# A change to a kernel

A Trainium2 kernel in raw Bass for eight cores. Each change is traced through the code before it is run; then its result is given, and at the end why.

## The inputs

From the reference program:

~~~python
D_MODEL = 1024
BATCH = 8
SEQ = 2048
DEPTH = 2
MIX_WIDTH = D_MODEL // 2
RET_HEADS = 4
RET_V_DIM = MIX_WIDTH // RET_HEADS
RET_QK_DIM = RET_V_DIM // 2
RET_CHUNK = 128
SC_WIDTH = MIX_WIDTH
SC_KERNEL = 3
CF_WIDTH = MIX_WIDTH
CF_KERNEL = 31
N_BRANCH = 3
D_FF = int(round(8 * D_MODEL / 3 / 256)) * 256
FFN_KERNEL = 3
ROPE_BASE = 10000.0
EPS = 1e-6
IN_SIZES = [RET_HEADS * RET_QK_DIM, RET_HEADS * RET_QK_DIM, MIX_WIDTH, MIX_WIDTH,
            SC_WIDTH, SC_WIDTH, SC_WIDTH, CF_WIDTH, CF_WIDTH, N_BRANCH * D_MODEL]
IN_WIDTH = sum(IN_SIZES)
def setup_inputs(seed: int = 0) -> dict:
    key = jax.random.key(seed)
    ks = jax.random.split(key, 20)
    f32 = jnp.float32
    def w(k, shape, fan_in):
        return jax.random.normal(k, shape, f32) * (fan_in ** -0.5)
    def gain(k, shape):
        return 1.0 + 0.02 * jax.random.normal(k, shape, f32)
    def small(k, shape):
        return 0.01 * jax.random.normal(k, shape, f32)
    L = DEPTH
    return {
        "x": jax.random.normal(ks[0], (BATCH, SEQ, D_MODEL), f32),
        "norm_mix_pre": gain(ks[1], (L, D_MODEL)),
        "norm_mix_post": gain(ks[2], (L, D_MODEL)),
        "norm_ffn_pre": gain(ks[3], (L, D_MODEL)),
        "norm_ffn_post": gain(ks[4], (L, D_MODEL)),
        "w_in": w(ks[5], (L, D_MODEL, IN_WIDTH), D_MODEL),
        "w_ret_out": w(ks[6], (L, MIX_WIDTH, D_MODEL), MIX_WIDTH),
        "sc_conv_w": w(ks[7], (L, SC_KERNEL, SC_WIDTH), SC_KERNEL),
        "w_sc_out": w(ks[8], (L, SC_WIDTH, D_MODEL), SC_WIDTH),
        "cf_conv_w": w(ks[9], (L, CF_KERNEL, CF_WIDTH), CF_KERNEL),
        "cf_conv_b": small(ks[10], (L, CF_WIDTH)),
        "cf_ln_g": gain(ks[11], (L, CF_WIDTH)),
        "cf_ln_b": small(ks[12], (L, CF_WIDTH)),
        "w_cf_out": w(ks[13], (L, CF_WIDTH, D_MODEL), CF_WIDTH),
        "w_o": w(ks[14], (L, D_MODEL, D_MODEL), D_MODEL),
        "w_up": w(ks[15], (L, D_MODEL, 2 * D_FF), D_MODEL),
        "ffn_conv_w": w(ks[16], (L, FFN_KERNEL, 2 * D_FF), FFN_KERNEL),
        "w_down": w(ks[17], (L, D_FF, D_MODEL), D_FF),
    }
~~~

## The kernel

This version passes the check below. Parts that the changes do not touch are left out, as marked.

~~~python
import numpy as np
import concourse.bass as bass
import concourse.mybir as mybir
from concourse.bass_utils import run_bass_kernel_spmd
F32 = mybir.dt.float32
BF16 = mybir.dt.bfloat16
AF = mybir.ActivationFunctionType
ALU = mybir.AluOpType
D = 1024
SEQ = 2048
NL = 2
NFF = 22
EPS = 1e-6
RING_B = 32 * 1024
LAG = {"m": 3, "f": 2}
PV_MIXPRE, PV_FFNPRE, PV_SCW, PV_CFW, PV_CFB, PV_LNG, PV_LNB, PV_FGW, PV_FVW = 0, 8, 16, 28, 156, 160, 164, 168, 234
NPV = 300
C_ID, C_DM, C_XI, C_ZS, C_GC, C_DL = 0, 128, 640, 896, 1152, 1154
NCST = 1186
def _blk(w):
# ... lines 21 to 28 stand in the diff
    blocks += [("up%d" % j, 8, 256) for j in range(NFF)]
    blocks += [("wd%d" % c, 2, 1024) for c in range(11)]
    offs = {}
    o = 0
    for name, kc, n in blocks:
        offs[name] = (o, kc, n)
        o += kc * n
# ... lines 36 to 47 stand in the diff
        s = slice(j * 128, (j + 1) * 128)
        parts["sc%d" % j] = np.concatenate([w_in[:, 1536:2048][:, s], w_in[:, 2048:2560][:, s], w_in[:, 2560:3072][:, s]], axis=1)
        parts["cf%d" % j] = np.concatenate([w_in[:, 3072:3584][:, s], w_in[:, 3584:4096][:, s]], axis=1)
    wro = np.asarray(inp["w_ret_out"][l], np.float32)
# ... lines 52 to 68 left out
    blocks, offs, total = weight_blocks()
    out = np.empty((128, total), np.float32)
    for name, kc, n in blocks:
# ... lines 72 to 74 left out
def prep_pv(inp, l):
    pv = np.zeros((128, NPV), np.float32)
# ... lines 77 to 92 left out
def make_consts():
    cst = np.zeros((128, NCST), np.float64)
    cst[:, C_ID:C_ID + 128] = np.eye(128)
    cst[:, C_DL:C_DL + 32] = np.tile(0.5 * np.eye(32), (4, 1))
# ... lines 97 to 105 left out
    for ch in range(2):
        hh = ch * 2 + p // 64
        xi = gam[hh][:, None] ** (np.arange(128)[None, :] + 1.0)
# ... lines 109 to 114 left out
    rope = np.stack([np.cos(ang), sign * np.sin(ang)], axis=0)
    return cst.astype(np.float32), rope.astype(np.float32)
class Sem:
    def __init__(self, nc, name):
        self.name = name
        self.h = nc.alloc_semaphore(name=name)
        self.n = 0
        self.at = {}
    def inc(self, key, by=1):
        self.n += by
        self.at[key] = self.n
        return by
    def note(self, key):
        self.at[key] = self.n
    def count(self, key):
        return self.at.get(key, 0)
class Sketch:
    def wait_ge(self, *a):
        return self
    def then_inc(self, *a):
        return self
# ... lines 136 to 143 left out
    def wait_ge(self, sem, key):
        v = sem.count(key)
        if self.past.get(sem.name, 0) < v:
            self.past[sem.name] = v
            self.e.wait_ge(sem.h, v)
class Banks:
    def __init__(self, first):
        self.first = first
        self.at = {}
# ... lines 153 to 157 left out
    def take(self, key, sem, freed_key, n=1, at=None):
        if at is None:
            if n == 2:
                self.g += self.g % 2
            at = self.g % self.size
            self.g += n
        free = self.freed[at:at + n]
        self.freed[at:at + n] = [(sem, freed_key)] * n
        self.at[key] = at
        return at, (free[0] if n == 1 else free)
def build():
    nc = bass.Bass("TRN2", target_bir_lowering=False, dynamic_dma_scratch_size=16384)
    blocks, offs, WCOLS = weight_blocks()
    x_d = nc.dram_tensor("x", [SEQ, D], F32, kind="ExternalInput").ap()
    wst_d = nc.dram_tensor("wst", [NL, 128, WCOLS], F32, kind="ExternalInput").ap()
    pv_d = nc.dram_tensor("pv", [128, NL, NPV], F32, kind="ExternalInput").ap()
    gbc_d = nc.dram_tensor("gbc", [NL, 4, 128, D], F32, kind="ExternalInput").ap()
    cst_d = nc.dram_tensor("cst", [128, NCST], F32, kind="ExternalInput").ap()
    rope_d = nc.dram_tensor("rope", [2, 128, SEQ], F32, kind="ExternalInput").ap()
    out_d = nc.dram_tensor("out", [SEQ, D], F32, kind="ExternalOutput").ap()
    X = nc.alloc_sbuf_tensor("X", [128, 8, D], F32)
    HT = nc.alloc_sbuf_tensor("HT", [128, 8, 1024], BF16)
    RING = nc.alloc_sbuf_tensor("RING", [128, RING_B // 2], BF16)
    CST = nc.alloc_sbuf_tensor("CST", [128, NCST], F32)
# ... lines 182 to 196 left out
    PS = nc.alloc_psum_tensor("PS", [128, 8, 512], F32)
    ARENA = nc.alloc_sbuf_tensor("arena", [128, 105 * 512], BF16)
    def place(kb, shape, dtype):
        n = int(np.prod(shape))
        o = int(kb * 512)
        a = ARENA[:, o:o + n * (2 if dtype == F32 else 1)]
        if dtype == F32:
            a = a.bitcast(F32)
        if len(shape) == 1:
            return a
        if len(shape) == 2:
            return a.rearrange("p (a b) -> p a b", a=shape[0])
        return a.rearrange("p (a b c) -> p a b c", a=shape[0], b=shape[1])
# ... lines 210 to 216 stand in the diff
    ON, AA = [place(60 + 2 * i, [512], F32) for i in range(2)], [place(64 + i, [512], BF16) for i in range(2)]
    PJ, BJ = [place(66 + 3 * i, [1026], BF16) for i in range(2)], [place(72 + 2 * i, [1024], BF16) for i in range(2)]
    DGS = [place(76 + i, [3, 128], BF16) for i in range(2)]
    G, CB = place(78, [4, 1056], BF16), [place(24 + 2 * j, [1024], BF16) for j in range(4)]
# ... lines 221 to 232 left out
    ident_f = CST[:, C_ID:C_ID + 128]
# ... lines 234 to 237 left out
    block_no = {b: i for i, b in enumerate(stream)}
# ... lines 239 to 247 left out
    def ring(s, name):
        lo, hi = lies[block_no[(s, name)]]
        return RING[:, lo // 2:hi // 2].rearrange("p (k n) -> p k n", n=offs[name][2])
# ... lines 251 to 257 stand in the diff
        ring_in = [Sem(nc, "ring_in%d" % i) for i in range(8)]
        out_sent = [Sem(nc, "out_sent%d" % i) for i in range(8)]
# ... lines 260 to 275 stand in the diff
        def bank(key):
            return PS[:, banks.at[key], :]
        def pair(key):
            b = banks.at[key]
# ... lines 280 to 285 left out
        def tensor_prog(pe):
            def block_ready(s, name):
                i = block_no[(s, name)]
                pe.wait_ge(ring_in[i % 8], i)
            def ht_ready(s, sub, t):
                pe.wait_ge(pre_act, (s, sub, t, "ht"))
            def transposes(s, sub, t, spare=None):
                k = (s, sub, t)
                if spare is None:
                    b, free = banks.take(("tr",) + k, pre_act, k + ("ht",))
                    pe.wait_ge(*free)
                else:
                    banks.at[("tr",) + k] = spare
                pe.wait_ge(pre_dve, k + ("hn",))
                for kc in range(8):
# ... lines 301 to 331 stand in the diff
                block_ready(s, "v")
                ht_ready(s, "m", i)
                b, free = banks.take(("v",) + k, ret_act, k + ("v",))
                pe.wait_ge(*free)
                for kc in range(8):
                    t = pe.e.matmul(PS[:, b, :], lhsT=HT[:, kc, tok], rhs=Wv[:, kc, :], start=kc == 0, stop=kc == 7)
                t.then_inc(ret_mm.h, ret_mm.inc(k + ("v",)))
                block_ready(s, "g")
                b, free = banks.take(("g",) + k, ret_act, k + ("g",))
                pe.wait_ge(*free)
# ... lines 342 to 356 stand in the diff
                    t = pe.e.matmul(bank(("s%d" % (o // 2),) + k)[:, (o % 2) * 128:(o % 2) * 128 + 128],
                                    lhsT=KT[rows, h // 2, tok], rhs=QT[rows, h // 2, tok], start=True, stop=True)
                t.then_inc(ret_mm.h, ret_mm.inc(k + ("s",)))
            def ret_out(s, i):
                l, hf = s % 2, s // 2
                n = hf * 8 + i
                tok = slice(i * 128, (i + 1) * 128)
                k = (s, i)
                for ab in range(2):
                    b, free = banks.take(("o%d" % ab,) + k, ret_act, k + ("on",), at=6 + ab)
                    pe.wait_ge(*free)
                pe.wait_ge(ret_act, k + ("v",))
# ... lines 369 to 381 left out
                if n < 15:
                    b, free = banks.take(("kv",) + k, ret_dve, k + ("rs",))
# ... lines 384 to 389 left out
            def ret_tail(s, i):
                k = (s, i)
                b, free = banks.take(("at",) + k, ret_act, k + ("art",))
                pe.wait_ge(*free)
                pe.wait_ge(ret_dve, k + ("aa",))
                for k4 in range(4):
                    t = pe.e.transpose(out=bank_b(("at",) + k)[:, k4 * 128:(k4 + 1) * 128],
                                       in_=AA[i % 2][:, k4 * 128:(k4 + 1) * 128], identity=IDB[:])
                t.then_inc(ret_mm.h, ret_mm.inc(k + ("at",)))
            def ret(s):
# ... lines 400 to 407 stand in the diff
                            ret_mm.note(("block", block_no[(s, name)]))
                        cf_conv(s, 0)
                    ret_out(s, i)
# ... lines 411 to 417 left out
            def sc_front(s, j):
                W = ring(s, "sc%d" % j)
                block_ready(s, "sc%d" % j)
                for pt in range(2):
                    for c in range(3):
                        key = (s, j, pt, c)
                        b, free = banks.take(("sc",) + key, sc_dve if c == 2 else sc_act, key)
# ... lines 425 to 430 left out
            def sc_tail(s, j):
                for pt in range(2):
                    key = (s, j, pt, "u")
                    b, free = banks.take(("sc",) + key, sc_dve, key)
# ... lines 435 to 447 left out
            def cf_front(s, j, pt):
                W = ring(s, "cf%d" % j)
                block_ready(s, "cf%d" % j)
                for c in range(2):
                    key = (s, j, pt, c)
                    b, free = banks.take(("cf",) + key, cf_dve, (s, j, pt))
                    if c == 1:
                        banks.freed[b] = (cf_act, key)
                    pe.wait_ge(*free)
                    for kc in range(8):
                        t = pe.e.matmul(PS[:, b, :], lhsT=W[:, kc, c * 128:(c + 1) * 128],
                                        rhs=HT[:, kc, pt * 512:(pt + 1) * 512], start=kc == 0, stop=kc == 7)
                    t.then_inc(cf_mm.h, cf_mm.inc(key))
                if pt == 1:
                    cf_mm.note(("block", block_no[(s, "cf%d" % j)]))
            def cf_conv(s, j):
                for pt in range(2):
                    key = (s, j, pt, "u")
                    b, free = banks.take(("cf",) + key, cf_act, (s, j, pt, "csq"))
# ... lines 467 to 474 left out
            def ln(s):
                for what, src in (("m", CB), ("e2", CSQ)):
                    key = (s, what)
                    b, free = banks.take(("ln",) + key, ln_act if what == "m" else ln_dve, (s, "msq") if what == "m" else (s, "var"), 2)
# ... lines 479 to 485 left out
            def merge(s):
                AB = [ART, AST, ACFT]
                for f in range(8):
                    W = ring(s, "gb%d" % f)
# ... lines 490 to 492 left out
                    for pt in range(2):
                        sl = slice(pt * 512, (pt + 1) * 512)
                        for br in range(3):
                            key = (s, f, pt, br)
                            b, free = banks.take(("mg",) + key, mrg_act, key)
# ... lines 498 to 502 left out
                            b, free = banks.take(("my",) + key, mrg_dve, key)
# ... lines 504 to 515 left out
            def wo(s):
                for t in range(8):
                    k = (s, "f", t)
                    pe.wait_ge(mrg_dve, (s, 7, t // 4, 2, "mt"))
                    b, free = banks.take(("y",) + k, post_dve, k + ("t",), 2)
# ... lines 521 to 533 left out
            def up(s):
                def take(j):
                    at = []
                    for gv in range(2):
                        b, free = banks.take(("up", s, j, gv), up_dve, (s, j, gv), 2)
                        for f in free:
                            pe.wait_ge(*f)
                        at.append(b)
                    return at
                def half(at, j, gv, pt):
                    W = ring(s, "up%d" % j)
# ... lines 545 to 551 left out
                at = [take(0), take(1)]
# ... lines 553 to 569 left out
                for j in range(2, NFF):
                    block_ready(s, "up%d" % j)
                    at = take(j)
# ... lines 573 to 575 left out
            def down(s):
                for t in range(8):
                    k = (s + 1, "m", t)
                    b, free = banks.take(("y",) + k, post_dve, k + ("t",), 2)
# ... lines 580 to 582 left out
                    pe.wait_ge(wd_in, (s, 10))
                    for h in range(2):
                        for kc in range(NFF):
                            y = pe.e.matmul(PS[:, b + h, :], lhsT=ACTT[:, kc, t * 128:(t + 1) * 128], rhs=WD[:, kc, h * 512:(h + 1) * 512],
                                            start=kc == 0, stop=kc == NFF - 1)
                    y.then_inc(y_mm.h, y_mm.inc(k))
                    if s + 1 < NS and t >= LAG["f"]:
# ... lines 590 to 599 stand in the diff
                merge(s)
                wo(s)
                up(s)
                down(s)
        def scalar_prog(act):
            def square_y(k):
                t = k[2]
                act.wait_ge(y_mm, k)
                act.wait_ge(post_act, (k[0], k[1], t - 2))
                act.e.activation(out=SQ[k[1]][t % 2], in_=pair(("y",) + k), func=AF.Square, scale=1.0 / 32.0,
                                 accum_out=NRM[:, 0, t:t + 1]).then_inc(post_act.h, post_act.inc(k))
            def square_x(k):
                s, sub, t = k
                if s in (0, 2) and sub == "m":
                    act.wait_ge(x_in[t], s)
# ... lines 615 to 617 left out
                act.e.activation(out=HN[sub][t % 2], in_=X[:, t, :], func=AF.Square, scale=1.0 / 32.0,
                                 accum_out=NRM[:, 2, t:t + 1]).then_inc(pre_act.h, pre_act.inc(k + ("ss",)))
            def evict(k):
                s, sub, t = k
                act.wait_ge(pre_mm, k)
                act.e.activation(out=HT[:, :, t * 128:(t + 1) * 128], in_=bank_w(("tr",) + k).rearrange("p (a b) -> p a b", b=128),
                                 func=AF.Copy).then_inc(pre_act.h, pre_act.inc(k + ("ht",)))
            def boundary(s, sub, lag):
                for t in range(8):
                    square_y((s, sub, t))
                    if s < NS:
                        if t >= 1:
                            square_x((s, sub, t - 1))
                        if t >= lag:
# ... lines 632 to 639 stand in the diff
                act.wait_ge(ret_mm, (s, i - 2, "kv"))
                act.e.activation(out=VB[i % 2], in_=bank(("v",) + k), func=AF.Copy).then_inc(ret_act.h, ret_act.inc(k + ("v",)))
                act.wait_ge(ret_mm, k + ("g",))
                act.wait_ge(ret_dve, (s, i - 2, "aa"))
                act.e.activation(out=SG[i % 2], in_=bank(("g",) + k), func=AF.Silu).then_inc(ret_act.h, ret_act.inc(k + ("g",)))
            def ret_norm(s, i):
# ... lines 646 to 652 left out
                a.then_inc(ret_act.h, ret_act.inc(k + ("on",)))
# ... lines 654 to 669 left out
            def cf_front(s, j, pt):
                key = (s, j, pt, 1)
                act.wait_ge(cf_mm, key)
                if j > 0:
                    act.wait_ge(cf_dve, (s, j - 1, pt))
                act.e.activation(out=SB[pt], in_=bank(("cf",) + key), func=AF.Tanh, scale=0.5).then_inc(cf_act.h, cf_act.inc(key))
# ... lines 676 to 700 left out
            def merge(s):
                for f in range(8):
                    for pt in range(2):
                        for br in range(3):
# ... lines 705 to 707 left out
                            act.e.activation(out=SGM[br], in_=bank(("mg",) + key), func=AF.Tanh, scale=0.5).then_inc(mrg_act.h, mrg_act.inc(key))
            def up(s):
                l, hf = s % 2, s // 2
                for j in range(NFF):
                    for gv, col in ((0, PV_FGW), (1, PV_FVW)):
# ... lines 713 to 717 left out
                        if hf == 0:
                            a = act.e.activation(out=FH[:, l, gv, j, :], in_=pair(("up",) + key)[:, 1022:1024], func=AF.Copy)
                        a.then_inc(up_act.h, up_act.inc(key))
                    act.wait_ge(up_dve, (s, j, 0))
# ... lines 722 to 740 stand in the diff
                cf_conv(s, 1)
                ret_norm(s, 7)
                cf_conv(s, 2)
# ... lines 744 to 756 left out
        def vector_prog(dve):
# ... lines 758 to 764 left out
            def post_add(k):
# ... lines 766 to 768 left out
                dve.e.scalar_tensor_tensor(out=X[:, t, :], in0=PN[sub][t % 2], scalar=NRM[:, 1, t:t + 1], in1=X[:, t, :],
                                           op0=ALU.mult, op1=ALU.add).then_inc(post_dve.h, post_dve.inc(k + ("x",)))
            def pre(k):
                s, sub, t = k
                dve.wait_ge(pre_pool, k)
                dve.wait_ge(gpre_in, (s, sub))
                dve.e.scalar_tensor_tensor(out=HN[sub][t % 2], in0=X[:, t, :], scalar=NRM[:, 3, t:t + 1], in1=GPRE[:],
                                           op0=ALU.mult, op1=ALU.mult).then_inc(pre_dve.h, pre_dve.inc(k + ("hn",)))
            def boundary(s, sub):
                for t in range(8):
                    post_gain((s, sub, t))
                    post_add((s, sub, t))
                    if s < NS and t >= 1:
# ... lines 782 to 811 stand in the diff
                k = (s, i)
                dve.wait_ge(ret_mm, k + ("kt",))
                dve.wait_ge(ret_mm, (s, i - 2, "kv"))
                dve.e.tensor_tensor(out=KZ[i % 2], in0=bank_b(("kt",) + k)[:, 0:256], in1=zsfull, op=ALU.mult
                                    ).then_inc(ret_dve.h, ret_dve.inc(k + ("kz",)))
                dve.wait_ge(ret_mm, k + ("s",))
                dve.wait_ge(ret_mm, (s, i - 2, "o"))
                for ab in range(2):
                    dve.e.tensor_tensor(out=SMK[i % 2][:, ab * 256:(ab + 1) * 256], in0=bank(("s%d" % ab,) + k)[:, 0:256],
                                        in1=dmask[:, ab * 256:(ab + 1) * 256], op=ALU.mult
                                        ).then_inc(ret_dve.h, ret_dve.inc(k + ("sm%d" % ab,)))
            def ret_state(s, i):
                l, hf = s % 2, s // 2
# ... lines 825 to 864 left out
            def sc_front(s, j):
                l, hf = s % 2, s // 2
# ... lines 867 to 876 left out
                for pt in range(2):
                    key = (s, j, pt)
                    dve.wait_ge(sc_mm, key + (2,))
                    dve.wait_ge(sc_act, key + (1,))
# ... lines 881 to 884 left out
            def sc_tail(s, j):
                for pt in range(2):
                    key = (s, j, pt)
                    dve.wait_ge(sc_mm, key + ("u",))
                    dve.wait_ge(sc_act, key + (0,))
                    dve.e.tensor_tensor(out=AST[:, j, pt * 512:(pt + 1) * 512], in0=bank(("sc",) + key + ("u",)),
                                        in1=BJ[j % 2][:, pt * 512:(pt + 1) * 512], op=ALU.mult
                                        ).then_inc(sc_dve.h, sc_dve.inc(key + ("u",)))
# ... lines 893 to 899 stand in the diff
                                            in1=w.unsqueeze(2).to_broadcast([128, 32, 32]), op=ALU.mult)
                t.then_inc(cf_dve.h, cf_dve.inc((s, "wt")))
            def cf_front(s, j, pt):
                l, hf = s % 2, s // 2
                if pt == 0:
                    dve.e.memset(G[:, j, 1054:1056], 0.0)
                    if hf == 0:
                        dve.e.memset(G[:, j, 0:30], 0.0)
                    else:
                        dve.e.tensor_copy(out=G[:, j, 0:30], in_=GH[:, l, j, :])
                key = (s, j, pt)
                dve.wait_ge(cf_mm, key + (0,))
                dve.wait_ge(cf_act, key + (1,))
                dve.e.scalar_tensor_tensor(out=G[:, j, 30 + pt * 512:30 + (pt + 1) * 512], in0=SB[pt], scalar=1.0, in1=bank(("cf",) + key + (0,)),
                                           op0=ALU.add, op1=ALU.mult).then_inc(cf_dve.h, cf_dve.inc(key))
                if pt == 1:
                    dve.wait_ge(cf_dve, (s, j, 1))
                    dve.e.tensor_copy(out=GH[:, l, j, :], in_=G[:, j, 1024:1054]).then_inc(cf_dve.h, cf_dve.inc((s, j, "gh")))
# ... lines 918 to 958 left out
            def up(s):
                l, hf = s % 2, s // 2
# ... lines 961 to 963 left out
                for j in range(NFF):
                    for gv, col in ((0, PV_FGW), (1, PV_FVW)):
# ... lines 966 to 968 left out
                        dve.wait_ge(up_act, key)
                        dve.e.scalar_tensor_tensor(out=acc[:, 1:1024], in0=u[:, 0:1023], scalar=PV[:, l, c + 1:c + 2], in1=acc[:, 1:1024],
                                                   op0=ALU.mult, op1=ALU.add).then_inc(up_dve.h, up_dve.inc(key + (1,)))
# ... lines 972 to 974 left out
                        if hf == 1:
                            v.then_inc(up_dve.h, up_dve.inc(key + (0,)))
                            dve.wait_ge(up_dve, key + (0,))
                            v = dve.e.tensor_tensor(out=acc[:, 0:2], in0=acc[:, 0:2], in1=HC[:, gv, j, :], op=ALU.add)
                        v.then_inc(up_dve.h, up_dve.inc(key))
                up_dve.note(("halos", s))
# ... lines 981 to 1005 stand in the diff
                for j in range(4):
                    if j < 3:
                        sc_front(s, j + 1)
# ... lines 1009 to 1014 left out
        def pool_prog(pool):
            loaded = [0]
# ... lines 1017 to 1031 left out
            def load(i):
                s, name = stream[i]
                o, kc, n = offs[name]
                lo, hi = lies[i]
                if over[i] >= 0:
                    pool.wait_ge(*used(over[i]))
                if i >= 8:
                    pool.wait_ge(*used(i - 8))
                pool.e.dma_start(out=RING[:, lo // 2:hi // 2].rearrange("p (a b) -> p a b", b=512),
                                 in_=wst_d[s % 2, :, o:o + kc * n].rearrange("p (a b) -> p a b", b=512)
                                 ).then_inc(ring_in[i % 8].h, ring_in[i % 8].inc(i, 16))
            def load_after(done):
                while loaded[0] < len(stream) and max(over[loaded[0]], loaded[0] - 8) <= done:
                    load(loaded[0])
                    loaded[0] += 1
            def root(dst, src, n, sem, key, eps=EPS):
                pool.e.tensor_scalar(out=dst, in0=src, scalar1=eps, scalar2=None, op0=ALU.add).then_inc(sem.h, sem.inc(key + ("eps",)))
                pool.wait_ge(sem, key + ("eps",))
                pool.e.tensor_tensor(out=dst, in0=dst, in1=HALF[:, 0:n], op=ALU.pow).then_inc(sem.h, sem.inc(key))
            def root_y(k):
                t = k[2]
                pool.wait_ge(post_act, k)
                root(NRM[:, 1, t:t + 1], NRM[:, 0, t:t + 1], 1, post_pool, k, 4 * EPS if k[1] == "f" else EPS)
            def root_x(k):
                t = k[2]
                pool.wait_ge(pre_act, k + ("ss",))
                root(NRM[:, 3, t:t + 1], NRM[:, 2, t:t + 1], 1, pre_pool, k)
            def boundary(s, sub):
                for t in range(8):
                    root_y((s, sub, t))
                    if s < NS and t >= 1:
                        root_x((s, sub, t - 1))
                if s < NS:
# ... lines 1065 to 1085 stand in the diff
                    pool.wait_ge(ln_dve, (s, "d", j))
                    pool.wait_ge(ln_act, (s, "rstd"))
                    pool.e.tensor_tensor(out=LNT[j % 2], in0=LNT[j % 2], in1=RSTD, op=ALU.mult).then_inc(ln_pool.h, ln_pool.inc((s, j)))
                for f in range(8):
# ... lines 1090 to 1092 left out
                for j in range(NFF):
                    if j > 0:
                        load_after(block_no[(s, "up%d" % (j - 1))])
                    if j % 2 == 1:
                        c = j // 2
                        o = offs["wd%d" % c][0]
                        pool.wait_ge(y_mm, ("block", block_no[(s, "wo1")]))
# ... lines 1100 to 1108 left out
        def sync_prog(sp):
            def x_load(s, t):
                n = s // 2 * 8 + t
                sp.e.dma_start(out=X[:, t, :], in_=x_d[n * 128:(n + 1) * 128, :]).then_inc(x_in[t].h, x_in[t].inc(s, 16))
            def gains(s, sub):
                if sub == "f":
                    sp.e.dma_start(out=GPOST[:], in_=gbc_d[s % 2, 1]).then_inc(gpost_in.h, gpost_in.inc((s, sub), 16))
                    sp.e.dma_start(out=GPRE[:], in_=gbc_d[s % 2, 2]).then_inc(gpre_in.h, gpre_in.inc((s, sub), 16))
                    return
                if s > 0:
                    sp.e.dma_start(out=GPOST[:], in_=gbc_d[(s - 1) % 2, 3]).then_inc(gpost_in.h, gpost_in.inc((s, sub), 16))
                if s < NS:
                    sp.e.dma_start(out=GPRE[:], in_=gbc_d[s % 2, 0]).then_inc(gpre_in.h, gpre_in.inc((s, sub), 16))
            def rope(s, pt):
                c = s // 2 * 1024 + pt * 512
                sp.e.dma_start(out=ROPE[pt], in_=rope_d[:, :, c:c + 512].rearrange("t p n -> p t n")
# ... lines 1125 to 1134 stand in the diff
                sp.wait_ge(pre_dve, (s, "m", 7, "hn"))
                gains(s, "f")
                for j in range(4):
                    sp.wait_ge(cf_dve, (s, j, "gh"))
                    for d in range(4):
                        for c in range(4):
                            sp.e.dma_start(out=SH[j][d * 32:(d + 1) * 32, c, :], in_=G[c * 32:(c + 1) * 32, j, d:d + 1052]
                                           ).then_inc(sh_in[j].h, sh_in[j].inc(s, 16))
                sp.wait_ge(pre_dve, (s, "f", 7, "hn"))
                gains(s + 1, "m")
                if s % 2 == 1:
                    for t in range(8):
                        n = s // 2 * 8 + t
                        sp.wait_ge(post_dve, (s + 1, "m", t, "x"))
# ... lines 1149 to 1182 left out
def kernel(**inputs):
# ... lines 1184 to 1186 left out
    pv = np.ascontiguousarray(np.stack([prep_pv(inputs, l) for l in range(NL)], axis=1))
# ... lines 1188 to 1191 left out
    cst, rope = make_consts()
# ... lines 1193 to 1196 left out
~~~

## The check

Each version is built for the chip and then run in the instruction-level simulator with its race detector on. The run must end, and the outputs must be finite and agree with the reference within bounds. A version can fail by a data race, a semaphore race, a deadlock, NaN or inf, wrong values, a read of memory that it has not written, or a refusal by the build. The simulator fills memory that was never written with NaN and refuses most reads of bytes that still belong to an earlier tile.

## Change 1, to the kernel above

~~~diff
--- before.py
+++ after.py
@@ -21,8 +21,8 @@
     K, n = w.shape
     return np.ascontiguousarray(w.reshape(K // 128, 128, n).transpose(1, 0, 2)).reshape(128, -1)
 def weight_blocks():
-    blocks = [("q", 8, 512), ("k", 8, 512), ("v", 8, 512), ("g", 8, 512)]
-    blocks += [("cf%d" % j, 8, 256) for j in range(4)]
+    blocks = [("k", 8, 256), ("q", 8, 256), ("cf0", 8, 256), ("v", 8, 512), ("g", 8, 512)]
+    blocks += [("cf%d" % j, 8, 256) for j in range(1, 4)]
     blocks += [("sc%d" % j, 8, 384) for j in range(4)]
     blocks += [("gb%d" % f, 1, 4608) for f in range(8)]
     blocks += [("wo0", 8, 512), ("wo1", 8, 512)]
@@ -36,12 +36,9 @@
     return blocks, offs, o
 def prep_layer_stream(inp, l):
     w_in = np.asarray(inp["w_in"][l], dtype=np.float32)
-    perm = np.array([h * 64 + (i + 32) % 64 for h in range(4) for i in range(64)])
-    q = w_in[:, 0:256]
-    k = w_in[:, 256:512]
     parts = {}
-    parts["q"] = np.concatenate([q, q[:, perm]], axis=1)
-    parts["k"] = np.concatenate([k, k[:, perm]], axis=1)
+    parts["q"] = w_in[:, 0:256]
+    parts["k"] = w_in[:, 256:512]
     parts["v"] = w_in[:, 512:1024]
     parts["g"] = w_in[:, 1024:1536]
     for j in range(4):
@@ -210,7 +207,7 @@
     ART, AST, ACFT = place(0, [4, 1024], BF16), place(8, [4, 1024], BF16), place(16, [4, 1024], BF16)
     QT, KT, QXT = place(24, [2, 1024], BF16), place(28, [2, 1024], BF16), place(32, [2, 1024], BF16)
     ROPE = [place(66, [2, 512], F32), place(36, [2, 512], F32)]
-    T1, T2 = [place(40 + 2 * i, [512], F32) for i in range(2)], [place(44 + 2 * i, [512], F32) for i in range(2)]
+    T1, PQ = [place(40 + 4 * i, [2, 512], F32) for i in range(2)], [place(8 + 4 * i, [2, 512], F32) for i in range(2)]
     CX, SB = [place(48 + 2 * i, [512], F32) for i in range(2)], [place(48 + 2 * i, [512], F32) for i in range(2)]
     VB, SG = [place(52 + i, [512], BF16) for i in range(2)], [place(54 + i, [512], BF16) for i in range(2)]
     KZ, SMK = [place(56 + i, [256], BF16) for i in range(2)], [place(58 + i, [512], BF16) for i in range(2)]
@@ -251,7 +248,7 @@
     def before(s, i):
         return (s, i - 1) if i > 0 else (s - 2, 7)
     with nc.cleanup_on_exit():
-        cst_in, pv_in, wd_in = Sem(nc, "cst_in"), Sem(nc, "pv_in"), Sem(nc, "wd_in")
+        id_in, cst_in, pv_in, wd_in = Sem(nc, "id_in"), Sem(nc, "cst_in"), Sem(nc, "pv_in"), Sem(nc, "wd_in")
         gpost_in, gpre_in = Sem(nc, "gpost_in"), Sem(nc, "gpre_in")
         x_in = [Sem(nc, "x_in%d" % i) for i in range(8)]
         rope_in = [Sem(nc, "rope_in%d" % i) for i in range(2)]
@@ -260,16 +257,16 @@
         sh_in = [Sem(nc, "sh_in%d" % i) for i in range(4)]
         pre_mm, qk_mm, ret_mm, sc_mm = Sem(nc, "pre_mm"), Sem(nc, "qk_mm"), Sem(nc, "ret_mm"), Sem(nc, "sc_mm")
         cf_mm, ln_mm, mrg_mm, y_mm, up_mm = Sem(nc, "cf_mm"), Sem(nc, "ln_mm"), Sem(nc, "mrg_mm"), Sem(nc, "y_mm"), Sem(nc, "up_mm")
-        pre_act, ret_act, sc_act, cf_act = Sem(nc, "pre_act"), Sem(nc, "ret_act"), Sem(nc, "sc_act"), Sem(nc, "cf_act")
+        pre_act, qk_act, ret_act, sc_act, cf_act = Sem(nc, "pre_act"), Sem(nc, "qk_act"), Sem(nc, "ret_act"), Sem(nc, "sc_act"), Sem(nc, "cf_act")
         ln_pool, ln_act, mrg_act, post_act, up_act = Sem(nc, "ln_pool"), Sem(nc, "ln_act"), Sem(nc, "mrg_act"), Sem(nc, "post_act"), Sem(nc, "up_act")
         cst_dve = Sem(nc, "cst_dve")
         pre_dve, qk_dve, ret_dve, sc_dve = Sem(nc, "pre_dve"), Sem(nc, "qk_dve"), Sem(nc, "ret_dve"), Sem(nc, "sc_dve")
         cf_dve, ln_dve, mrg_dve, post_dve = Sem(nc, "cf_dve"), Sem(nc, "ln_dve"), Sem(nc, "mrg_dve"), Sem(nc, "post_dve")
         up_dve = Sem(nc, "up_dve")
         pre_pool, post_pool, ret_pool, up_pool = Sem(nc, "pre_pool"), Sem(nc, "post_pool"), Sem(nc, "ret_pool"), Sem(nc, "up_pool")
-        sems = [cst_in, pv_in, wd_in, gpost_in, gpre_in, *x_in, *rope_in, *ring_in, *out_sent, *sh_in,
+        sems = [id_in, cst_in, pv_in, wd_in, gpost_in, gpre_in, *x_in, *rope_in, *ring_in, *out_sent, *sh_in,
                 pre_mm, qk_mm, ret_mm, sc_mm, cf_mm, ln_mm, mrg_mm, y_mm, up_mm,
-                pre_act, ret_act, sc_act, cf_act, ln_act, mrg_act, post_act, up_act,
+                pre_act, qk_act, ret_act, sc_act, cf_act, ln_act, mrg_act, post_act, up_act,
                 cst_dve, pre_dve, qk_dve, ret_dve, sc_dve, cf_dve, ln_dve, mrg_dve, post_dve, up_dve,
                 pre_pool, post_pool, ret_pool, up_pool, ln_pool]
         banks = Banks((cst_in, "none"))
@@ -301,31 +298,22 @@
                     tr = pe.e.transpose(out=bank_w(("tr",) + k)[:, kc * 128:(kc + 1) * 128], in_=HN[sub][t % 2][:, kc * 128:(kc + 1) * 128],
                                         identity=IDB[:])
                 tr.then_inc(pre_mm.h, pre_mm.inc(k))
-            def late_transposes(s, sub, lag):
-                for t in range(8 - lag, 8):
-                    transposes(s, sub, t)
-            def qk(s):
-                for pt in range(2):
-                    for which in ("q", "k"):
-                        W = ring(s, which)
-                        block_ready(s, which)
-                        ht_ready(s, "m", pt * 4 + 3)
-                        for c in range(2):
-                            for half in range(2):
-                                key = (s, which, pt, c, half)
-                                b, free = banks.take(("qk",) + key, qk_dve, key)
-                                pe.wait_ge(*free)
-                                for kc in range(8):
-                                    t = pe.e.matmul(PS[:, b, :], lhsT=W[:, kc, half * 256 + c * 128:half * 256 + (c + 1) * 128],
-                                                    rhs=HT[:, kc, pt * 512:(pt + 1) * 512], start=kc == 0, stop=kc == 7)
-                                t.then_inc(qk_mm.h, qk_mm.inc(key))
-                        if pt == 1:
-                            qk_mm.note(("block", block_no[(s, which)]))
-                    if pt == 0:
-                        late_transposes(s, "m", LAG["f"])
-            def ret_front(s, i):
-                l, hf = s % 2, s // 2
-                n = hf * 8 + i
+            def qk(s, which, pt):
+                W = ring(s, which)
+                block_ready(s, which)
+                ht_ready(s, "m", pt * 4 + 3)
+                key = (s, which, pt)
+                b, free = banks.take(("qk",) + key, qk_dve, key + (1,), 2)
+                for f in free:
+                    pe.wait_ge(*f)
+                for c in range(2):
+                    for kc in range(8):
+                        t = pe.e.matmul(PS[:, b + c, :], lhsT=W[:, kc, c * 128:(c + 1) * 128],
+                                        rhs=HT[:, kc, pt * 512:(pt + 1) * 512], start=kc == 0, stop=kc == 7)
+                t.then_inc(qk_mm.h, qk_mm.inc(key))
+                if pt == 1:
+                    qk_mm.note(("block", block_no[(s, which)]))
+            def ret_vg(s, i):
                 tok = slice(i * 128, (i + 1) * 128)
                 k = (s, i)
                 Wv, Wg = ring(s, "v"), ring(s, "g")
@@ -342,15 +330,19 @@
                 for kc in range(8):
                     t = pe.e.matmul(PS[:, b, :], lhsT=HT[:, kc, tok], rhs=Wg[:, kc, :], start=kc == 0, stop=kc == 7)
                 t.then_inc(ret_mm.h, ret_mm.inc(k + ("g",)))
+            def ret_scores(s, i):
+                tok = slice(i * 128, (i + 1) * 128)
+                k = (s, i)
                 b, free = banks.take(("kt",) + k, ret_dve, k + ("kz",))
                 pe.wait_ge(*free)
-                pe.wait_ge(qk_dve, (s, "rope", "k", i // 4, 1))
+                pe.wait_ge(qk_dve, (s, "rope", "k", i // 4))
                 for c in range(2):
                     t = pe.e.transpose(out=bank_b(("kt",) + k)[:, c * 128:(c + 1) * 128], in_=KT[:, c, tok], identity=IDB[:])
                 t.then_inc(ret_mm.h, ret_mm.inc(k + ("kt",)))
                 for ab in range(2):
                     b, free = banks.take(("s%d" % ab,) + k, ret_dve, k + ("sm%d" % ab,))
                     pe.wait_ge(*free)
+                pe.wait_ge(qk_dve, (s, "rope", "q", i // 4))
                 for h in range(4):
                     o = HS[h]
                     rows = slice((h % 2) * 64, (h % 2) * 64 + 64)
@@ -400,8 +392,14 @@
                 banks.size = 6
                 cf_front(s, 0, 0)
                 for i in range(8):
-                    ret_front(s, i)
-                    if i < 7:
+                    ret_vg(s, i)
+                    if i == 0:
+                        cf_front(s, 0, 1)
+                        qk(s, "k", 1)
+                    ret_scores(s, i)
+                    if i == 0:
+                        qk(s, "q", 1)
+                    elif i < 7:
                         cf_front(s, (i + 1) // 2, (i + 1) % 2)
                     else:
                         for name in ("v", "g"):
@@ -590,10 +588,14 @@
                         transposes(s + 1, "m", t - LAG["f"])
                 y_mm.note(("down", s))
             pe.wait_ge(cst_dve, "idb")
-            for t in range(8 - LAG["f"]):
+            for t in range(4):
                 transposes(0, "m", t)
             for s in range(NS):
-                qk(s)
+                qk(s, "k", 0)
+                transposes(s, "m", 6 if s > 0 else 4)
+                qk(s, "q", 0)
+                for t in range(7 if s > 0 else 5, 8):
+                    transposes(s, "m", t)
                 ret(s)
                 ln(s)
                 sc(s)
@@ -632,8 +634,19 @@
                             evict((s, sub, t - lag))
                 if s < NS:
                     square_x((s, sub, 7))
-                    for t in range(8 - lag, 8):
-                        evict((s, sub, t))
+                    if sub == "f":
+                        for t in range(8 - lag, 8):
+                            evict((s, sub, t))
+            def exchange(s, which, pt):
+                key = (s, which, pt)
+                w = 0 if which == "k" else 1
+                b = banks.at[("qk",) + key]
+                act.wait_ge(qk_mm, key)
+                if pt == 1:
+                    act.wait_ge(qk_dve, (s, "rope", which, 0))
+                for r in range(4):
+                    a = act.e.activation(out=PQ[w][(r ^ 1) * 32:(r ^ 1) * 32 + 32], in_=PS[r * 32:(r + 1) * 32, b:b + 2, :], func=AF.Copy)
+                a.then_inc(qk_act.h, qk_act.inc(key))
             def ret_front(s, i):
                 k = (s, i)
                 act.wait_ge(ret_mm, k + ("v",))
@@ -722,19 +735,28 @@
                     act.e.activation(out=ACC[j % 2][0], in_=ACC[j % 2][0], func=AF.Silu).then_inc(up_act.h, up_act.inc((s, j, "s")))
             for t in range(8):
                 square_x((0, "m", t))
-                if t >= 1:
+                if 1 <= t <= 4:
                     evict((0, "m", t - 1))
-            evict((0, "m", 7))
-            act.wait_ge(pv_in, "pv")
             for s in range(NS):
+                evict((s, "m", 6 if s > 0 else 4))
+                exchange(s, "k", 0)
+                for t in range(7 if s > 0 else 5, 8):
+                    evict((s, "m", t))
+                exchange(s, "q", 0)
+                if s == 0:
+                    act.wait_ge(pv_in, "pv")
                 cf_front(s, 0, 0)
                 for i in range(8):
                     ret_front(s, i)
+                    if i == 0:
+                        cf_front(s, 0, 1)
+                        exchange(s, "k", 1)
+                        exchange(s, "q", 1)
                     if i >= 1:
                         ret_norm(s, i - 1)
-                    if i < 7:
+                    if 1 <= i < 7:
                         cf_front(s, (i + 1) // 2, (i + 1) % 2)
-                    else:
+                    elif i == 7:
                         cf_conv(s, 0)
                     if i >= 1:
                         ret_tail(s, i - 1)
@@ -782,30 +804,31 @@
                         pre((s, sub, t - 1))
                 if s < NS:
                     pre((s, sub, 7))
-            def qk(s):
-                for pt in range(2):
-                    dve.wait_ge(rope_in[pt], s)
-                    rp = ROPE[pt]
-                    for which in ("q", "k"):
-                        dst = QT if which == "q" else KT
-                        for c in range(2):
-                            key = (s, which, pt, c)
-                            dve.wait_ge(qk_mm, key + (0,))
-                            dve.e.tensor_tensor(out=T1[c], in0=bank(("qk",) + key + (0,)), in1=rp[:, 0, :], op=ALU.mult
-                                                ).then_inc(qk_dve.h, qk_dve.inc(key + (0,)))
-                            dve.wait_ge(qk_mm, key + (1,))
-                            dve.e.tensor_tensor(out=T2[c], in0=bank(("qk",) + key + (1,)), in1=rp[:, 1, :], op=ALU.mult
-                                                ).then_inc(qk_dve.h, qk_dve.inc(key + (1,)))
-                            dve.wait_ge(qk_dve, key + (1,))
-                            dve.e.tensor_tensor(out=dst[:, c, pt * 512:(pt + 1) * 512], in0=T1[c], in1=T2[c], op=ALU.add
-                                                ).then_inc(qk_dve.h, qk_dve.inc((s, "rope", which, pt, c)))
-                            if which == "q":
-                                dve.wait_ge(qk_dve, (s, "rope", which, pt, c))
-                                for r4 in range(4):
-                                    cs = slice(pt * 512 + r4 * 128, pt * 512 + (r4 + 1) * 128)
-                                    t = dve.e.tensor_tensor(out=QXT[:, c, cs], in0=QT[:, c, cs],
-                                                            in1=CST[:, C_XI + c * 128:C_XI + (c + 1) * 128], op=ALU.mult)
-                                t.then_inc(qk_dve.h, qk_dve.inc((s, "qx", pt)))
+            def cosine(s, which, pt):
+                key = (s, which, pt)
+                b = banks.at[("qk",) + key]
+                dve.wait_ge(rope_in[pt], s)
+                dve.wait_ge(qk_mm, key)
+                dve.e.tensor_tensor(out=T1[0 if which == "k" else 1], in0=PS[:, b:b + 2, :],
+                                    in1=ROPE[pt][:, 0, :].unsqueeze(1).to_broadcast([128, 2, 512]), op=ALU.mult
+                                    ).then_inc(qk_dve.h, qk_dve.inc(key + (0,)))
+            def sine(s, which, pt):
+                key = (s, which, pt)
+                w, dst = (0, KT) if which == "k" else (1, QT)
+                cols = slice(pt * 512, (pt + 1) * 512)
+                dve.wait_ge(qk_act, key)
+                dve.e.tensor_tensor(out=PQ[w], in0=PQ[w], in1=ROPE[pt][:, 1, :].unsqueeze(1).to_broadcast([128, 2, 512]), op=ALU.mult
+                                    ).then_inc(qk_dve.h, qk_dve.inc(key + (1,)))
+                dve.wait_ge(qk_dve, key + (1,))
+                dve.e.tensor_tensor(out=dst[:, :, cols], in0=T1[w], in1=PQ[w], op=ALU.add
+                                    ).then_inc(qk_dve.h, qk_dve.inc((s, "rope", which, pt)))
+                if which == "q":
+                    dve.wait_ge(qk_dve, (s, "rope", which, pt))
+                    xi = CST[:, C_XI:C_XI + 256].rearrange("p (c n) -> p c n", n=128)
+                    dve.e.tensor_tensor(out=QXT[:, :, cols].rearrange("p c (r n) -> p c r n", n=128),
+                                        in0=QT[:, :, cols].rearrange("p c (r n) -> p c r n", n=128),
+                                        in1=xi.unsqueeze(2).to_broadcast([128, 2, 4, 128]), op=ALU.mult
+                                        ).then_inc(qk_dve.h, qk_dve.inc((s, "qx", pt)))
             def ret_front(s, i):
                 l, hf = s % 2, s // 2
                 n = hf * 8 + i
@@ -893,7 +916,7 @@
             def cf_taps(s):
                 l = s % 2
                 dve.wait_ge(cf_mm, (s - 1, 3, 1, "u"))
-                dve.wait_ge(qk_dve, (s, "rope", "k", 1, 1))
+                dve.wait_ge(qk_dve, (s, "rope", "q", 1))
                 for j in range(4):
                     w = PV[:, l, PV_CFW + j * 32:PV_CFW + (j + 1) * 32]
                     t = dve.e.tensor_tensor(out=WT[:, j], in0=CST[:, C_DL:C_DL + 32].unsqueeze(1).to_broadcast([128, 32, 32]),
@@ -981,25 +1004,39 @@
             dve.e.memset(RS[:], 0.0)
             dve.e.memset(RB[:], 0.0).then_inc(ret_dve.h, ret_dve.inc(("state", 0)))
             ret_dve.note(("state", 1))
-            dve.wait_ge(cst_in, "cst")
+            dve.wait_ge(id_in, "id")
             dve.e.tensor_copy(out=IDB[:], in_=ident_f)
             dve.e.memset(ONEC[:], 1.0 / 512.0).then_inc(cst_dve.h, cst_dve.inc("idb"))
             for t in range(8):
                 pre((0, "m", t))
-            dve.wait_ge(pv_in, "pv")
+            dve.wait_ge(cst_in, "cst")
             for s in range(NS):
                 if s >= 2:
                     ret_dve.at[("state", s)] = ret_dve.count((s - 2, 7, "rb"))
-                qk(s)
-                cf_taps(s)
+                cosine(s, "k", 0)
+                cosine(s, "q", 0)
+                sine(s, "k", 0)
+                sine(s, "q", 0)
                 cf_front(s, 0, 0)
                 for i in range(8):
+                    if i == 0:
+                        cf_front(s, 0, 1)
+                        cosine(s, "k", 1)
                     ret_front(s, i)
+                    if i == 0:
+                        sine(s, "k", 1)
                     if i >= 1:
                         ret_norm(s, i - 1)
-                    if i < 7:
+                    if 1 <= i < 7:
                         cf_front(s, (i + 1) // 2, (i + 1) % 2)
                     ret_state(s, i)
+                    if i == 0:
+                        cosine(s, "q", 1)
+                        sine(s, "q", 1)
+                        if s == 0:
+                            dve.wait_ge(pv_in, "pv")
+                    elif i == 2:
+                        cf_taps(s)
                 ret_norm(s, 7)
                 ln_var(s)
                 sc_front(s, 0)
@@ -1065,21 +1102,21 @@
                     root_x((s, sub, 7))
             pool.e.memset(HALF[:], -0.5).then_inc(ret_pool.h, ret_pool.inc("half"))
             pool.wait_ge(ret_pool, "half")
-            for b in range(4):
-                if b > 0:
-                    pool.wait_ge(x_in[3 if b == 1 else 7], 0)
-                load(b)
-                loaded[0] += 1
+            for t in range(8):
+                if t in (0, 1, 4, 5, 6):
+                    load(loaded[0])
+                    loaded[0] += 1
+                root_x((0, "m", t))
             load_after(-1)
-            for t in range(8):
-                root_x((0, "m", t))
             for s in range(NS):
-                load_after(block_no[(s, "q")])
-                load_after(block_no[(s, "k")])
                 for i in range(8):
+                    if i == 1:
+                        load_after(block_no[(s, "k")])
+                    elif i == 2:
+                        load_after(block_no[(s, "q")])
                     pool.wait_ge(ret_dve, (s, i, "mv"))
                     root(SM[:, 4:8], SM[:, 20:28].rearrange("p (h t) -> p h t", t=2)[:, :, 1], 4, ret_pool, (s, i, "rstd"))
-                for b in range(block_no[(s, "v")], block_no[(s, "cf3")] + 1):
+                for b in range(block_no[(s, "cf0")], block_no[(s, "cf3")] + 1):
                     load_after(b)
                 for j in range(4):
                     load_after(block_no[(s, "sc%d" % j)])
@@ -1125,10 +1162,13 @@
                                ).then_inc(rope_in[pt].h, rope_in[pt].inc(s, 16))
             x_load(0, 0)
             gains(0, "m")
-            sp.e.dma_start(out=CST[:], in_=cst_d).then_inc(cst_in.h, cst_in.inc("cst", 16))
-            for t in range(1, 8):
+            sp.e.dma_start(out=ident_f, in_=cst_d[:, C_ID:C_ID + 128]).then_inc(id_in.h, id_in.inc("id", 16))
+            for t in range(1, 4):
                 x_load(0, t)
             rope(0, 0)
+            for t in range(4, 8):
+                x_load(0, t)
+            sp.e.dma_start(out=CST[:, C_DM:], in_=cst_d[:, C_DM:]).then_inc(cst_in.h, cst_in.inc("cst", 16))
             rope(0, 1)
             sp.e.dma_start(out=PV[:], in_=pv_d).then_inc(pv_in.h, pv_in.inc("pv", 16))
             for s in range(NS):
~~~

### Trace

1. Hunks in order.
 - Weight order becomes k, q, cf0, v, g, cf1.. with k and q 256 columns wide; the permuted copies go.
 - `T1` becomes two [2,512] F32 tiles at 40 and 44 KB, `PQ` two at 8 and 12 KB; `T2` goes.
 - New semaphores `id_in` and `qk_act`.
 - PE: `qk(s, which, pt)` takes a bank pair; `ret_front` splits into `ret_vg` and `ret_scores`; pt 1 of q and k moves into i = 0; transposes are reordered.
 - ACT: late evictions move, `exchange` is added.
 - DVE: `cosine`, `sine`; `cf_taps` moves to i = 2.
 - Pool: first loads interleave with `root_x`; `load_after` moves.
 - SP: CST loads in two parts.

2. Ring. Block sizes in KB: k 4, q 4, cf0 4, v 8, g 8, cf1 4 fill exactly 32. Five loads at t = 0, 1, 4, 5, 6 bring k to g; `load_after(-1)` can bring cf1. The code forming `lies` and `over` is left out. If blocks lie contiguously with a wrap, cf2 lies over k and cf3 over q; Pool loads them at i = 1 and i = 2, after the k and q notes made by pt 1 in i = 0. PE needs cf2 only at i = 3. Even if a later pass loads cf1 only at i = 1, that load precedes Pool's wait for `(s, 1, "mv")`, so PE's cf1 wait at i = 1 is met. No cycle.

3. First trips for s = 0. Transposes 0..3 take banks 0..3, k0 takes 4 and 5, transpose 4 takes 6. For q0, g = 7 is rounded to 8, giving banks 0 and 1, freed by evictions 0 and 1. Transposes 5, 6, 7 take 2, 3, 4. Bank 4 waits for `qk_dve` (k,0,1), which needs `exchange(s, "k", 0)`; ACT issues that before evictions 5..7. DVE's `cosine(s, "q", 0)` in front of `sine(s, "k", 0)` needs only PE's q0, already ahead of transpose 7. If `square_x` reuses `HN[t % 2]` after transpose t-2 (those waits are left out), t = 7 needs transpose 5, which does not need it. This closes.

4. Inside `ret`, size 6. g = 11: cf(0,0) takes 5 and 0, v 1, g 2, cf(0,1) 3 and 4, then g = 17 becomes 18 and k1 takes 0 and 1. kt takes 2, scores 3 and 4, q1 (g = 23 to 24) takes 0 and 1, waiting for `sine(s, "k", 1)`. DVE runs that after `ret_front(0)`, whose scores PE issues before q1. ACT runs `exchange(s, "k", 1)` before `exchange(s, "q", 1)`. No deadlock. At i = 1 to 6 the cf calls run from (1,0) to (3,1), as before.

5. Is the partition exchange legal and right? `PQ[w][(r ^ 1) * 32:...]` reads quadrant r and writes quadrant r^1, starts 0/32/64/96. The old `(i + 32) % 64` swaps 32-row halves within 64, the same map. The read spans two banks in dim 1, 1024 elements in all; the Trainium skill allows one instruction to read several PSUM banks. The QXT operand [128,2,4,128] has three free dims, within the three-dimensional tensor_tensor patterns. Values agree.

6. Reuse of PQ and T1. Exchange pt 1 has `act.wait_ge(qk_dve, (s, "rope", which, 0))`, which follows the add that reads PQ. T1 is rewritten on DVE after that same rope count was waited for, since `sine(s, "q", 0)` waits for a later count. AST shares 8..16 KB: the previous merge reads it on PE before the next qk matmul, and `qk_mm` orders ACT after that. The other arena places at 8..16 KB are left out.

7. Constants. `id_in` covers columns 0..127 for `IDB`; `dve.wait_ge(cst_in, "cst")` precedes the first xi and mask read on DVE. `pv_in` is waited for before `cf_taps` at i = 2, and that function now waits for `(s, "rope", "q", 1)`, the last rope add.

8. Who reads the qk banks? PE's last matmul of a pair does `t.then_inc(qk_mm.h, qk_mm.inc(key))`. ACT has `act.wait_ge(qk_mm, key)` and then four reads of `PS[r * 32:(r + 1) * 32, b:b + 2, :]`. DVE has `dve.wait_ge(qk_mm, key)` and then `in0=PS[:, b:b + 2, :]` over all 128 partitions. Both wake on the same increment. Does anything order cosine against exchange?

9. For (0,k,0), banks 4 and 5: cosine waits `rope_in[0]` and `qk_mm`, never `qk_act`. Exchange pt 0 waits `qk_mm` only, never `qk_dve` key (0). `qk_act` is waited for in `sine`, after cosine; that orders sine behind exchange, and leaves cosine free. At pt 1 exchange waits the pt 0 rope add, which precedes cosine pt 1 and does not order the pair. So ScalarE and VectorE read the same two banks, in all four quadrants, with no edge between them, for (0,k,0) and at pt 1.

10. Does it matter that both are reads? The Trainium skill's PSUM page counts reads against reads as a collision: a ScalarE read with a VectorE read on one bank and quadrant raised the error in 20 of 20 runs, and colliding readers mostly got wrong data. In the printed code the other banks do not show this: `cf_front` gives c = 0 to DVE and c = 1 to ACT, and `up` makes DVE wait on `up_act` after both ACT reads.

11. Does the release of the bank hide it? `banks.take(("qk",) + key, qk_dve, key + (1,), 2)` protects the next PE write, since sine's multiply follows both reads. It says nothing about the two readers. At s = 0, k0, DVE may arrive late because of `cst_in`; for (s,q,0) and for pt 1 timing may also differ. The lack of order does not depend on timing.

12. Weighing. Waits, ring, banks, slots and values close on the printed lines. The one open fault is the unordered ACT and DVE access to the same qk banks, a PSUM bank conflict by the skill's rule. Whether the detector reports two reads is the remaining doubt. The forecast is a bank conflict between `exchange` and `cosine`, met at the first q or k pair.

Verdict before the run: it fails with a data race (chance of passing: 37 in 100).

### Result

The version failed with a data race.

~~~text
PsumBankConflict: PSUM bank conflict (core 0): DVE READ(PS) and the earlier Activation READ(PS) both use PSUM bank 4, partitions 0-31, and nothing orders them: the earlier instruction is Activation instruction #14 and engine DVE is only synchronized with Activation instructions through #12.
Prior Instruction I-12937 : ACT Activation out=[dt.float32@arena_set+862208:[[26880, 32], [1, 1024]]] in=[dt.float32@PS_set+2048:[[4096, 32], [1, 1024]], 0, 1, 0] func=ActivationFunctionType.Copy 
Current Instruction I-15489 : DVE TensorTensor out=[dt.float32@arena_set+10240:[[26880, 128], [1, 1024]]] in=[dt.float32@PS_set+2048:[[4096, 128], [1, 1024]], dt.float32@arena_set+16896:[[26880, 128], [0, 2], [1, 512]]] op=AluOpType.mult  update:S[qk_dve]++1
~~~

## Trying a fix

Steps 8 to 10 found this. PS bank 4 belongs to the (0,"k",0) pair: Activation #14 is a read by `exchange`, and the DVE TensorTensor is `cosine`. DVE is synchronized only through #12. A `qk_act` wait in `cosine` orders every pair, provided `sine(s, "k", 0)` precedes `cosine(s, "q", 0)`.

~~~diff
--- before.py
+++ after.py
@@ -810,4 +810,5 @@
                 dve.wait_ge(rope_in[pt], s)
                 dve.wait_ge(qk_mm, key)
+                dve.wait_ge(qk_act, key)
                 dve.e.tensor_tensor(out=T1[0 if which == "k" else 1], in0=PS[:, b:b + 2, :],
                                     in1=ROPE[pt][:, 0, :].unsqueeze(1).to_broadcast([128, 2, 512]), op=ALU.mult
@@ -1015,6 +1016,6 @@
                     ret_dve.at[("state", s)] = ret_dve.count((s - 2, 7, "rb"))
                 cosine(s, "k", 0)
+                sine(s, "k", 0)
                 cosine(s, "q", 0)
-                sine(s, "k", 0)
                 sine(s, "q", 0)
                 cf_front(s, 0, 0)
~~~

Each `cosine` now follows all four reads of its `exchange`. The new risk is a cycle: at s = 0 transpose 7 needs bank 4 from `sine(s, "k", 0)`, and `exchange(s, "q", 0)` follows eviction 7. The swapped calls free bank 4 first, so this closes. At pt 1 `exchange` needs only earlier rope adds and its matmuls. Left-out arena tenants at 8 to 16 KB and left-out waits on old `qk_dve` keys could hide a second fault, but passing is likelier. Chance of passing: 72 in 100.

The patched version passed the check.

The run confirms that a `qk_act` wait in `cosine`, with the pt 0 calls swapped, clears the conflict; the patched version was not run on a chip. The patch cures it. It gives up `cosine` beside its own `exchange`, and `cosine(s, "q", 0)` before `sine(s, "k", 0)`. The wait is what orders the readers; the swap, not tested alone, avoids the cycle at s = 0.

## Why change 1 failed

The deciding rule, that two engines may not use one PSUM bank and quadrant unordered even when both only read, stands on the Trainium skill's PSUM page and in the message. Before the change DVE alone read the qk banks, so the matmul's count and the bank's release were order enough. Overlapping reads can go wrong on a chip, with mostly wrong data by that page's measurements.

The trace in hindsight. Steps 8 to 10 decided it. Step 4's start, "g = 11", is false for s = 0: by step 3's own count g is 10 after q0 and 13 after transposes 5 to 7, and the printed `banks.size = 6` does not change g. So cf(0,0) takes banks 1 and 2, and k1 and q1 both take 2 and 3. Its finding of no deadlock stands, since q1 still reuses the pair of k1 and waits for the same sine. Step 3's closure rests on `cosine(s, "q", 0)` needing only PE's q0; with a `qk_act` wait in `cosine` that no longer holds, which is why the patched version swaps two calls. Step 2 rested on the unprinted `lies` and `over`, step 3 on unprinted `square_x` waits, step 6 on unprinted arena places. The doubt in step 12, whether two reads are reported, is settled by the message. The patched version keeps the ring order, the quadrant exchange and the moved `cf_taps`, so the check accepts those.

To carry over. When a change gives a PSUM bank a second reader on another engine, check that something orders the two readers, by a direct wait or through other waits, unless they keep to different quadrants. A shared wait on the matmul does not order them, and two unordered reads of one bank and quadrant can collide too.
